# A change to a kernel

A Trainium2 kernel in Tile. Each change is traced through the code before it is run; then its result is given, and at the end why.

## The inputs

From the reference program:

~~~python
D_MODEL = 1024
BATCH = 1
SEQ = 256
DEPTH = 1
FOURIER_GROUPS = 4
FOURIER_GROUP_DIM = 128
D_FOURIER = FOURIER_GROUPS * FOURIER_GROUP_DIM
D_CONV = D_MODEL
CONV_WIDTH = 3
N_BRANCHES = 2
D_IN_PROJ = D_FOURIER + 3 * D_CONV + N_BRANCHES * D_MODEL
N_EXPERTS = 16
EC_CAPACITY = 2
D_EXPERT = 2048
N_MOD = 6
RMS_EPS = 1e-6
PLE_DIM = 256
EPS = 1e-6
LRU_WIDTH = 1024
LRU_BLOCKS = 8
LRU_BLOCK = LRU_WIDTH // LRU_BLOCKS
LRU_CONV = 4
LRU_C = 8.0
N_HEADS = 8
HEAD_DIM = 128
N_KV_HEADS = 2
GROUP = N_HEADS // N_KV_HEADS
ATTN_WIDTH = N_HEADS * HEAD_DIM
KV_WIDTH = N_KV_HEADS * HEAD_DIM
IDX_HEADS = 8
IDX_DIM = 64
TOPK_MAX = 256
Q_BLOCK = 128
N_BUCKETS = 32
MAX_DISTANCE = 128
D_FF = 3072
FFN_CONV = 3
IN_SPLITS = (LRU_WIDTH, LRU_WIDTH, ATTN_WIDTH, KV_WIDTH, KV_WIDTH,
             IDX_HEADS * IDX_DIM, IDX_DIM, IDX_HEADS, D_MODEL, D_MODEL)
IN_WIDTH = sum(IN_SPLITS)
DEPTH_3 = 2
N_MIXERS = 3
HEAD_DIM_3 = 64
N_HEADS_3 = D_MODEL // HEAD_DIM_3
D_FF_3 = 2816
def setup_inputs(seed=0):
    out = dict(first_inputs(seed))
    for name, value in second_inputs(seed + 1).items():
        if name != "x":
            out[name + "_2"] = value
    for name, value in third_inputs(seed + 2).items():
        if name != "x":
            out[name + "_3"] = value
    return out
def setup_inputs(seed=0):
    import zlib
    import numpy as np
    out = dict(_drawn_inputs(seed))
    spreads = {}
    factors = {'g_norm_mix': 3.415,
     'b_gate': 7.129,
     'g_norm_moe': 4.852,
     'b_router': 8.0,
     'lru_conv_b_2': 3.728,
     'lru_ba_2': 8.0,
     'lru_bx_2': 8.0,
     'q_norm_2': 7.429,
     'k_norm_2': 7.9,
     'ffn_conv_b_2': 8.0,
     'ple_norm_2': 6.779,
     'ffn1_norm_3': 8.0,
     'mix_norm_3': 8.0,
     'ffn2_norm_3': 8.0,
     'nsa_ck_pe_3': 8.0,
     'swa_sinks_3': 166.33,
     'final_norm_3': 186.408,
     'nsa_cv_pe_3': 8.0}
    for name, (base, spread) in spreads.items():
        noise = np.random.default_rng([zlib.crc32(name.encode()), seed]).standard_normal(out[name].shape)
        drawn = base * np.exp(spread * noise) if base else spread * noise
        out[name] = jnp.asarray(drawn.astype(out[name].dtype))
    for name, factor in factors.items():
        out[name] = (out[name] * factor).astype(out[name].dtype)
    return out
~~~

## The kernel

This version passes the check below. Parts that the changes do not touch are left out, as marked.

~~~python
from contextlib import ExitStack
import numpy as np
import concourse.bass as bass
import concourse.tile as tile
from concourse import mybir
F32 = mybir.dt.float32
F32R = mybir.dt.float32r
AF = mybir.ActivationFunctionType
OP = mybir.AluOpType
AX = mybir.AxisListType
PSUM = bass.MemoryType.PSUM
P = 128
D = 1024
S = 256
# ... lines 15 to 28 left out
    pos, tile_i, at = {}, 0, 0
# ... lines 30 to 41 left out
    for name, (t, at, m) in pos.items():
        rows[t, at:at + m] = given[name].reshape(m, P)
    return rows
def host_constants():
# ... lines 46 to 66 left out
    diag = np.where(k <= q, 0.0, 1.0)
# ... lines 68 to 81 left out
class Stream:
    def __init__(self, kn, slots, wb, cap=4096):
        self.kn, self.cap, self.slots, self.wb = kn, cap, slots, wb
        self.units, self.chunks = [], []
        self.extra, self.extra_n = None, 0
        self.out_perm = self.out_extra = self.out_dense = self.busy = 0
        self.next_dma = self.next_prep = self.next_use = 0
        self.open = None
        self.phase = self.stop = None
        self.owed = []
    def slot(self, name, dt):
        return self.kn.slotp.tile([P, self.cap], dt, name=name, tag="slot", bufs=self.kn.SLOTS)
# ... lines 94 to 138 left out
        at = [i * nk // parts for i in range(parts + 1)]
# ... lines 140 to 157 left out
        kn = self.kn
# ... lines 159 to 191 left out
        kn = self.kn
# ... lines 193 to 242 left out
class Kern:
    SLOTS = 6
    WB = 3
    def __init__(self, ctx, tc, A, out, stages=(1, 2, 3)):
        self.tc, self.nc, self.A, self.out, self.stages = tc, tc.nc, A, out, stages
        nc = self.nc
        self.V, self.SC, self.G, self.T = nc.vector, nc.scalar, nc.gpsimd, nc.tensor
        self.slotp = ctx.enter_context(tc.tile_pool(name="slots", bufs=1))
        self.fx = ctx.enter_context(tc.tile_pool(name="fixed", bufs=1))
        self.ps = ctx.enter_context(tc.tile_pool(name="ps", bufs=1, space=PSUM))
        self.dram = ctx.enter_context(tc.tile_pool(name="scratch", bufs=1, space=bass.MemoryType.DRAM))
        ctx.enter_context(tc.manual_schedule())
        self.st = Stream(self, self.SLOTS, self.WB)
        self.late, self.tails = [], []
        self.fine = False
        self.clock = 0
        self.bgs = []
        self.norm = None
    def pool(self, name, side="left"):
        return self.tc.tile_pool(name=name, bufs=1, side=side, reuse_waits="tile")
# ... lines 263 to 266 left out
        return self.ps.tile([P, 512], F32, name=name, tag="A", bufs=8)
    psB = psA
    def mm(self, out, lhsT, rhs, start, stop):
        self.nc.tensor.matmul(out, lhsT, rhs, start=start, stop=stop, skip_group_check=True)
    def col(self, name, i):
        t, at, n = self.pos[name]
        assert i < n
        return self.PT[:, t * P + at + i:t * P + at + i + 1]
    def cols(self, name, i0=0, n=None):
        t, at, m = self.pos[name]
        n = m - i0 if n is None else n
        return self.PT[:, t * P + at + i0:t * P + at + i0 + n]
    def split(self, hi, lo, src, scale=None):
        if scale is None:
            self.SC.activation(hi, src, AF.Copy)
            self.V.tensor_tensor(lo, src, hi, op=OP.subtract)
        else:
            self.SC.activation(hi, src, AF.Copy, scale=scale)
            self.V.scalar_tensor_tensor(lo, src, scale, hi, op0=OP.mult, op1=OP.subtract)
# ... lines 286 to 290 left out
    def lin_fm(self, w, x, ps, start=True, stop=True, fs=(0, 1), cut=None):
        wh, wl = w
        xh, xl = x
        nk = wh.shape[1]
        whole = cut is None and stop
        for k0, k1 in self.cuts(nk, cut):
            for f in fs:
                o = ps[:, f * 256:(f + 1) * 256]
                c = slice(f * P, (f + 1) * P)
                if self.fine and cut is None and f == 1 and nk == 8:
                    self.tick()
                for k in range(k0, k1):
                    self.mm(o, wh[:, k, c], xh[:, k, :], start and k == 0 and (f == fs[0] or whole), False)
                    self.mm(o, wh[:, k, c], xl[:, k, :], False, False)
                    self.mm(o, wl[:, k, c], xh[:, k, :], False, stop and k == nk - 1)
    def lin_tm(self, w, x, ps, cut=None):
# ... lines 307 to 309 left out
        for k0, k1 in self.cuts(nk, cut):
            for t in range(2):
# ... lines 312 to 315 left out
                for k in range(k0, k1):
                    self.mm(o, xh[:, k, c], wh[:, k, :], k == 0 and (t == 0 or cut is None), False)
                    self.mm(o, xh[:, k, c], wl[:, k, :], False, False)
                    self.mm(o, xl[:, k, c], wh[:, k, :], False, k == nk - 1)
    def after(self, f):
        self.late.append(f)
    def advance(self, n):
        todo, rest = self.late[:n], self.late[n:]
        keep = []
        self.late = []
        for f in todo:
            g = f if hasattr(f, "__next__") else f()
            if hasattr(g, "__next__"):
                try:
                    (self.tails if next(g) else keep).append(g)
                except StopIteration:
                    pass
        self.late = keep + rest + self.late
    def tick(self):
        self.clock += 1
        self.advance(len(self.late))
        for g in self.tails:
            next(g)
        self.late, self.tails = self.tails + self.late, []
# ... lines 340 to 342 left out
    def step(self, products, evac=None, now=False):
        if self.fine:
            products()
            if self.norm is not None:
                self.norm.pe_step()
            if now:
                for _ in evac():
                    pass
                evac = None
            self.tick()
            if evac is not None:
                g = evac()
                if g is not None:
                    next(g, None)
                    self.late.append(g)
            return
        n = len(self.late)
        self.clock += 2
        products()
        if self.norm is not None:
            self.st.settle()
            self.norm.pe_step()
        self.advance(n)
        if now:
            evac()
        elif evac is not None:
            self.late.append(evac)
        self.st.settle()
        for g in self.tails:
            next(g)
        self.late, self.tails = self.tails + self.late, []
        self.background()
# ... lines 375 to 380 left out
    def flush(self):
        while self.late or self.tails:
            self.late, self.tails = self.tails + self.late, []
            self.advance(len(self.late))
    def drain(self, g):
        while g in self.bgs:
            n = len(self.late)
            try:
                next(g)
            except StopIteration:
# ... lines 391 to 403 stand in the diff
        else:
            for f in range(2):
                kn.SC.activation(sq[:, f * 256:(f + 1) * 256], x2[:, f * 256:(f + 1) * 256], AF.Square, scale=self.gain(2 * self.n + f))
        if self.n == 3 and self.late:
            self.last = sq
        elif self.n:
            kn.G.tensor_tensor(self.acc, self.acc, sq, op=OP.add)
        self.n += 1
# ... lines 412 to 417 stand in the diff
                c = (i % 2) * 256 + t * P
                kn.mm(ps[:, t:t + 1], (self.acc, self.last)[i // 2][:, c:c + P], kn.ones[:, 0:1], i == 0, i == n - 1)
        return ps[:, 0:2]
    def root(self, m, n=D):
        kn = self.kn
        ms = kn.fx.tile([P, 2], F32, name="ms", tag="ms", bufs=2)
        kn.V.tensor_scalar(ms, m, 1.0 / n, EPS, op0=OP.mult, op1=OP.add)
        rc = kn.fx.tile([P, 2], F32, name="rc", tag="rc", bufs=4)
        kn.G.tensor_tensor(rc, ms, kn.nhalf[:, 0:2], op=OP.pow)
        return rc
    def columns(self):
        self.rc = self.root(self.mean())
    def rows(self, rc=None):
        kn = self.kn
        rc = self.rc if rc is None else rc
        ps = kn.psB("rps")
        for t in range(2):
            kn.mm(ps[:, t * P:(t + 1) * P], rc[:, t:t + 1].to_broadcast([P, P]), kn.ident, True, True)
        rb = kn.fx.tile([P, 256], F32, name="rb", tag="rb", bufs=2)
        kn.SC.activation(rb, ps[:, 0:256], AF.Copy)
        self.rb = rb
        return rb
# ... lines 440 to 445 stand in the diff
        self.state += 1
    @property
# ... lines 448 to 453 stand in the diff
        self.first.kn = kn
        self.state = self.n = 0
        self.owed = []
        self.ps = kn.psB("nps")
    def pair(self, x2):
        kn = self.kn
        sq = kn.fx.tile([P, 512], F32, name="nacc", tag="nacc", bufs=2)
        kn.SC.activation(sq, x2, AF.Square)
        self.owed.append((self.n, sq))
        self.n += 1
        if self.n < 3:
            self.add()
    def add(self):
        j, sq = self.owed.pop(0)
        for f in range(2):
            k = 2 * j + f
            for t in range(2):
                c = f * 256 + t * P
                self.kn.mm(self.ps[:, 2 * t:2 * t + 2], sq[:, c:c + P], self.sums[:, k, :], k == 0 and t == 0, k == 7)
    def columns(self):
        kn = self.kn
# ... lines 475 to 477 left out
        r1 = self.first.rc = self.root(m[:, 0])
        m2 = kn.fx.tile([P, 2], F32, name="m2", tag="ms", bufs=2)
        kn.V.tensor_tensor(m2, m[:, 1], r1, op=OP.mult)
        kn.V.tensor_tensor(m2, m2, r1, op=OP.mult)
        r2 = self.root(m2)
        self.rc = kn.fx.tile([P, 2], F32, name="r12", tag="rc", bufs=4)
        kn.V.tensor_tensor(self.rc, r1, r2, op=OP.mult)
    def rows(self, rc=None):
        kn = self.kn
        super().rows()
        rb = self.first.rows()
        def scale():
            for h in range(4):
                yield
                for k in (2 * h, 2 * h + 1):
                    kn.V.scalar_tensor_tensor(kn.xT[:, k, :], kn.xT[:, k, :], self.g1(k), rb, op0=OP.mult, op1=OP.mult)
        kn.bgs.append(scale())
class Next:
    def __init__(self, kn, gain, norm=None, at=None):
        self.kn, self.gain = kn, gain
        self.hi, self.lo = (kn.act("xgh"), kn.act("xgl")) if at is None else (at[:, 0], at[:, 1])
        self.norm = norm or Norm(kn)
    def pair(self, j):
        kn = self.kn
# ... lines 502 to 507 stand in the diff
def load_rows(kn, pool, t0, t1, q):
    rows = pool.tile([P, t1 - t0, P], F32, name=f"rows{t0}")
    n = kn.used[t0] if t1 == t0 + 1 else P
    q.dma_start(rows[:n], kn.A["rows"][t0:t1, :n, :].rearrange("t r p -> r t p"))
    for t in range(t0, t1):
        kn.rows[t] = rows[:, t - t0, :]
def setup(kn, pool):
    nc, A = kn.nc, kn.A
    kn.pos, n = row_layout()
    fx = kn.fx
    kn.used = [0] * n
    for t, at, m in kn.pos.values():
        kn.used[t] = at + m
    kn.rows = {}
    kn.xin = kn.bigp.tile([P, 2, D], F32, name="xin", tag="big")
# ... lines 523 to 526 left out
    kn.ident = fx.tile([P, P], F32, name="ident")
    nc.scalar.dma_start(kn.ident, A["const_ident"])
    kn.ones = fx.tile([P, 4], F32, name="ones")
    nc.vector.memset(kn.ones, 1.0)
    kn.nhalf = fx.tile([P, 8], F32, name="nhalf")
    nc.gpsimd.memset(kn.nhalf, -0.5)
    kn.PT = fx.tile([P, (n - 1) * P + kn.used[-1]], F32, name="PT")
    kn.identr = fx.tile([P, P], F32R, name="identr")
    kn.xT = fx.tile([P, 8, S], F32, name="xT")
def params(kn, t):
    ps = kn.psB("pt")
    n = kn.used[t]
    kn.T.transpose(ps[:, :n], kn.rows[t][:n, :], kn.ident[:n, :n])
    kn.V.tensor_copy(kn.PT[:, t * P:t * P + n], ps[:, :n])
def turn_x(kn):
    for j in range(4):
        ps = kn.psB("xps")
        for f in range(2):
            for t in range(2):
                kn.T.transpose(ps[:, f * 256 + t * P:f * 256 + (t + 1) * P], kn.xin[:, t, (2 * j + f) * P:(2 * j + f + 1) * P], kn.ident)
        kn.V.tensor_copy(kn.xT[:, 2 * j:2 * j + 2, :].rearrange("p a b -> p (a b)"), ps)
def flat(ap):
    return ap.rearrange("p a b -> p (a b)")
# ... lines 550 to 585 left out
def plan_experts(kn):
    st, A = kn.st, kn.A
    kn.ue = {}
    for e in range(16):
        for nm in ("w_gate_e", "w_up_e"):
            W = A[nm][0, e].rearrange("(c p i) n -> c p (i n)", p=P, i=2)
            for c in range(4):
                kn.ue[e, nm, c] = st.rows(2, 2, 2048, W[c])
        W = A["w_down_e"][0, e].rearrange("(c p i) n -> c p (i n)", p=P, i=4)
# ... lines 595 to 598 left out
class Blocks:
    def __init__(self, tiles):
        self.tiles = tiles
# ... lines 602 to 604 left out
def block_one(kn, outer):
    nc, A, st, V, SC, G = kn.nc, kn.A, kn.st, kn.V, kn.SC, kn.G
    modp = outer.enter_context(kn.pool("mods"))
    with ExitStack() as ctx:
# ... lines 609 to 612 left out
        def act(name, dt=F32R):
            return pool.tile([P, 8, S], dt, name=name, tag="act", bufs=6)
        def half_act(name):
            return pool.tile([P, 2, 2, S], F32R, name=name, tag="half", bufs=2)
# ... lines 617 to 623 left out
        def ada(c):
# ... lines 625 to 631 left out
            part = pool.tile([P, 512], F32, name="part", tag="part", bufs=2)
# ... lines 633 to 645 left out
        rc = nrm.root(ms)
# ... lines 647 to 678 left out
        def u_unit(j):
            ps = kn.psA()
            w = st.take(kn.u1["u", j])
            def evac():
# ... lines 683 to 759 left out
        for j in range(8):
            ps = kn.psA()
            w = st.take(kn.u1["g", j])
            def evac(ps=ps, j=j):
# ... lines 764 to 772 left out
        for j in range(4):
# ... lines 774 to 777 left out
            def half(pa=pa, ga=ga):
                V.tensor_tensor(flat(ga), pa, flat(ga), op=OP.mult)
            def evac(pb=None, j=j, ga=ga, gb=gb):
# ... lines 781 to 795 left out
    for j in range(4):
        ps = kn.psA()
        w = st.take(kn.u1["wo", j])
        def evac(ps=ps, j=j):
# ... lines 800 to 810 left out
class Route:
    def __init__(self, kn, outer, nrm, par):
        V = kn.V
        self.kn, self.nrm = kn, nrm
        self.ohp = outer.enter_context(kn.pool("ohp")).tile([P, 2, 512], F32, name="ohp")
        self.ctx = ExitStack()
        rp = self.pool = self.ctx.enter_context(kn.pool("route"))
        self.wa, br, self.iot = par
        self.af = af = rp.tile([P, 8], F32, name="af")
        V.tensor_scalar(af, kn.mod[:, 32:40], 1.0, None, op0=OP.add)
        V.tensor_tensor(af, af, kn.cols("g_norm_moe"), op=OP.mult)
        self.brow = rp.tile([P, 16], F32, name="brow")
        self.ab = rp.tile([P, 2, 8], F32, name="ab")
        ab0 = rp.tile([P, 16], F32, name="ab0")
        V.tensor_copy(ab0[:, 0:8], af)
        V.tensor_copy(ab0[:, 8:16], kn.mod[:, 24:32])
        self.pts = []
        self.lq = None
        def rows():
            ps = kn.psB("brps")
            for k in range(8):
                kn.mm(ps[0:16, 0:1], self.wa[:, k, :], kn.mod[:, 24 + k:25 + k], k == 0, k == 7)
            V.tensor_tensor(self.wa, self.wa, af[:, :, None].to_broadcast([P, 8, 16]), op=OP.mult)
            V.tensor_tensor(br, br, ps[0:16, 0:1], op=OP.add)
            yield
            ps = kn.psB("brps")
            kn.mm(ps[:, 0:16], br.to_broadcast([16, P]), kn.ident[0:16, 0:16], True, True)
            V.tensor_copy(self.brow, ps[:, 0:16])
        def order():
            ps = kn.psB("abT")
            kn.T.transpose(ps[0:16, 0:P], ab0, kn.ident)
            r16 = rp.tile([16, P], F32, name="r16")
            V.tensor_copy(r16, ps[0:16, 0:P])
            yield
            ps = kn.psB("abp")
            for f in range(2):
                for i in range(2):
                    kn.mm(ps[64 * f:64 * f + 64, 16 * i:16 * i + 16], r16.rearrange("r (m i) -> r i m", i=2)[:, i, :], kn.ident[0:16, 0:16], True, True)
            for f in range(2):
                o = slice(64 * f, 64 * f + 64)
                for n in range(2):
                    V.tensor_copy(self.ab[o, n, :].rearrange("p (c i) -> p c i", i=2),
                                  ps[o, 0:32].rearrange("p (i n c f) -> p n f c i", i=2, n=2, f=2)[:, n, f])
        kn.after(rows)
        kn.after(order)
    def pair(self, j):
        kn = self.kn
        if j == 0:
            self.lq = kn.psB("lq")
        if j == 3:
            self.nrm.columns()
        ps = kn.psA("htp")
        at = [(k, t) for k in (2 * j, 2 * j + 1) for t in range(2)]
        for k, t in at:
            kn.mm(self.lq[:, t * 16:(t + 1) * 16], kn.xT[:, k, t * P:(t + 1) * P], self.wa[:, k, :], k == 0 and t == 0, k == 7)
        for k, t in at:
            kn.T.transpose(ps[:, t * 256 + (k % 2) * P:t * 256 + (k % 2 + 1) * P], kn.xT[:, k, t * P:(t + 1) * P], kn.ident)
        self.pts.append(ps)
def experts(kn, route, outer, more):
    nc, A, st, V, SC, G = kn.nc, kn.A, kn.st, kn.V, kn.SC, kn.G
    mod, xT = kn.mod, kn.xT
    with ExitStack() as ctx:
        ohp = route.ohp
        with route.ctx:
            rp = route.pool
            rc = route.nrm.rc
# ... lines 877 to 948 left out
        acc = [kn.psA("moeacc") for _ in range(4)]
# ... lines 950 to 962 left out
        follow = kn.follow = None
        for e in range(16):
# ... lines 965 to 985 left out
            for c in range(4):
                ch = kn.ue[e, "w_down_e", c]
                w = st.view(ch)
                for h in range(2):
                    for i in range(4):
                        kn.mm(py[h][32 * i:32 * i + 32, :], hT[:, i, 32 * c:32 * c + 32], w[:, i, h * 512:(h + 1) * 512], c == 0, c == 3)
                st.free(ch)
            y = pool.tile([P, D], F32, name="y", tag="y", bufs=2)
            SC.activation(y[:, 0:512], py[0], AF.Copy)
# ... lines 995 to 998 left out
        if more:
            follow = kn.follow = Next(kn, lambda k: g12[:, k:k + 1], TwoNorms(kn, lambda k: kn.col("g_final", k), sums), xg)
        for j in range(4):
            for f in range(2):
                k = 2 * j + f
                V.scalar_tensor_tensor(xT[:, k, :], acc[j][:, f * 256:(f + 1) * 256], mod[:, 40 + k:41 + k], xT[:, k, :], op0=OP.mult, op1=OP.add)
            if follow is not None:
                follow.pair(j)
# ... lines 1007 to 1028 left out
def ffn(kn, plan, nx, gated, add, nxt, lend=0):
    st, sizes = kn.st, plan["sizes"]
    last = len(sizes) - 1
    hs, acc, cur = {}, None, {}
    follow = None
    for it in plan["order"]:
        if it[0] in ("gate", "up"):
# ... lines 1036 to 1039 left out
            if it[0] == "gate":
                cur["g"] = ps
                kn.step(lambda: kn.lin_fm(w, nx.x, ps, cut=(2, 4, 6) if p == 0 else None))
            else:
                if q == 0:
                    hs[g] = (kn.act("hh"), kn.act("hl")) if g != 1 else (kn.act2("hh"), kn.act2("hl"))
                def evac(p=p, q=q, g=g, pg=cur["g"], pu=ps):
                    o = slice(2 * q, 2 * q + 2)
                    t = yield from gated(p, pg, pu)
                    yield
                    kn.SC.activation(hs[g][0][:, o, :], t, AF.Copy)
                    kn.V.tensor_tensor(hs[g][1][:, o, :], t, hs[g][0][:, o, :], op=OP.subtract)
                kn.step(lambda: kn.lin_fm(w, nx.x, ps), evac)
        else:
            _, g, j, u = it
            if g == last - 1 and j == 0:
                st.slots -= lend
            if acc is None:
                acc = [kn.psA("acc") for _ in range(4)]
            if g == last and j == 0:
                kn.flush()
                follow = nxt()
            w = st.take(u)
            n = sizes[g]
            x = (hs[g][0][:, :n], hs[g][1][:, :n])
# ... lines 1065 to 1071 stand in the diff
    st = kn.st
    u = kn.u2 = {}
    W = kn.A["w_in_2"][0]
    kw = lambda a, b: W[:, a:b].rearrange("(k p) n -> p k n", p=P)
    o_ki = 4096
    u["ki"] = st.unit(3, 8, 256, [((0, P), (0, 64), kw(o_ki, o_ki + 64)), ((0, P), (64, 256), kw(o_ki, o_ki + 192))])
# ... lines 1078 to 1080 left out
def plan_two(kn):
# ... lines 1082 to 1086 left out
    W = A["w_in_2"][0]
    o_q, o_k, o_v, o_qi, o_ga, o_gb = 2048, 3072, 3328, 3584, 4168, 5192
    col = dict(q=(W, o_q), lx=(W, 0), lg=(W, 1024), ga=(W, o_ga), gb=(W, o_gb), qi=(W, o_qi), k=(W, o_k), v=(W, o_v), lb=(A["w_lru_br_2"][0], 0))
    def add(key):
        w, c = col[key[0] if isinstance(key, tuple) else key]
        u[key] = st.linear(ph, w, 0, 8, c + 256 * (key[1] if isinstance(key, tuple) else 0))
# ... lines 1093 to 1107 left out
    kn.ffn2 = plan_ffn(st, ph, A["w_up_2"][0], 3072, A["w_down_2"][0])
# ... lines 1109 to 1111 left out
def prepare_two(kn, pool):
    nc, A, V, SC = kn.nc, kn.A, kn.V, kn.SC
    fx = kn.fx
# ... lines 1115 to 1124 left out
    ps = kn.psB("t5")
    kn.mm(ps[0:8, 0:384], rbt, oh, True, True)
# ... lines 1127 to 1130 left out
    kn.t5 = scr
    sp = kn.sp4 = fx.tile([P, 8], F32, name="sp4")
# ... lines 1133 to 1135 left out
    SC.activation(t[0], t[0], AF.Sigmoid, scale=-1.0)
    V.tensor_scalar(t[1], t[0], -1.0, 2.0, op0=OP.mult, op1=OP.add)
    V.reciprocal(t[1], t[1])
    V.tensor_tensor(t[0], t[0], t[1], op=OP.mult)
    V.tensor_tensor(t[1], t[0], t[0], op=OP.mult)
    V.tensor_scalar(t[2], t[1], 1.0 / 17, 1.0 / 15, op0=OP.mult, op1=OP.add)
    for n in (13, 11, 9, 7, 5, 3, 1):
        V.tensor_tensor(t[2], t[2], t[1], op=OP.mult)
        V.tensor_scalar(t[2], t[2], 1.0 / n, None, op0=OP.add)
    V.tensor_tensor(t[2], t[2], t[0], op=OP.mult)
    V.tensor_scalar(t[3], lam, -1.0, 0.0, op0=OP.mult, op1=OP.max)
    V.scalar_tensor_tensor(sp, t[2], 2.0, t[3], op0=OP.mult, op1=OP.add)
    V.tensor_scalar(sp, sp, 4.0, None, op0=OP.mult)
def mixer_two(kn, nx):
    nc, A, st, V, SC, G = kn.nc, kn.A, kn.st, kn.V, kn.SC, kn.G
    u = kn.u2
    xT, act = kn.xT, kn.act
    with ExitStack() as ctx:
        pool = ctx.enter_context(kn.pool("two"))
        def ring(name, tag, bufs, dt=F32):
# ... lines 1156 to 1160 left out
        norm = nx.norm
        kn.norm = norm
        p3 = lambda ps: ps.rearrange("p (a b) -> p a b", a=2)
        def unit(key, products, evac=None, x=None, **kw):
# ... lines 1165 to 1213 left out
        def recurrence():
            for q in range(4):
# ... lines 1216 to 1219 left out
                pss = []
# ... lines 1221 to 1288 left out
        def bias_rows(g):
            W = h4("W4")
            nc.gpsimd.dma_start(W, bass.AP(tensor=kn.t5.tensor, offset=kn.t5.offset + 4 * g * P * 384 + 127, ap=[[383, P], [P * 384, 4], [1, S]]))
            return W
        def index():
            todo = [(t, hp) for t in range(2) for hp in range(4)]
            pend = []
            while todo or pend:
                now = []
# ... lines 1298 to 1321 left out
        def part(g, t):
# ... lines 1323 to 1329 left out
            pss = []
# ... lines 1331 to 1388 left out
        unit("ki", kn.lin_fm, ki_evac, cut=4)
        for j in range(2):
            unit(("qi", j), kn.lin_fm, qi_evac(j))
        V.tensor_tensor(rc2, norm.rc, norm.rc, op=OP.mult)
        att = attention()
        kn.bgs.append(att)
        unit(("lx", 0), kn.lin_fm, lx_evac(0))
        unit("k", kn.lin_tm, head_norm(flat(kT), kn.col("k_norm_2", 0)))
# ... lines 1397 to 1400 left out
        def sig_evac(dst, j):
            def run(ps):
                m = dst[:, 2 * j:2 * j + 2, :]
                V.tensor_tensor(m, p3(ps), norm.rb2, op=OP.mult)
                yield
                SC.activation(flat(m), flat(m), AF.Sigmoid)
            return run
        def q_unit(j):
            unit(("q", j), kn.lin_tm, head_norm(flat(qT[:, 2 * j:2 * j + 2, :]), kn.col("q_norm_2", 0)))
        for key in u["middle"]:
            n, j = key if isinstance(key, tuple) else (key, 0)
            if n == "lx":
                unit(key, kn.lin_fm, lx_evac(j))
            elif n == "q":
                q_unit(j)
            elif n == "v":
                unit(key, kn.lin_tm, v_evac)
            else:
                unit(key, kn.lin_fm, sig_evac(m1, j))
        yh, yl = act("yh"), act("yl")
        for j in range(4):
            def lg_evac(ps, j=j):
                o = slice(2 * j, 2 * j + 2)
# ... lines 1424 to 1426 left out
                V.tensor_tensor(p3(t), p3(ps), norm.rb2, op=OP.mult)
# ... lines 1428 to 1431 left out
                G.tensor_tensor(t, t, flat(ua[:, o, :]), op=OP.mult)
                SC.activation(yh[:, o, :], p3(t), AF.Copy)
                yield
                V.tensor_tensor(yl[:, o, :], p3(t), yh[:, o, :], op=OP.subtract)
            unit(("lg", j), kn.lin_fm, lg_evac)
        gb = None
        for key in u["later"]:
            n, j = key
            if n == "lb":
                if j == 0:
                    kn.flush()
                def lb_evac(ps, j=j):
                    m = flat(m1[:, 2 * j:2 * j + 2, :])
                    V.tensor_tensor(m, ps, m, op=OP.mult)
                unit(key, kn.lin_fm, lb_evac, x=(yh, yl))
            else:
                if gb is None:
                    gb = act("gb", F32)
                unit(key, kn.lin_fm, sig_evac(gb, j))
# ... lines 1451 to 1454 left out
        for j in range(4):
            def evac(ps, j=j):
                o = slice(2 * j, 2 * j + 2)
                t = ring("mt", "k2", 4)
                V.tensor_tensor(t, ps, flat(gb[:, o, :]), op=OP.mult)
                V.tensor_tensor(t, t, flat(m1[:, o, :]), op=OP.add)
                kn.split(mh[:, o, :], ml[:, o, :], p3(t))
# ... lines 1462 to 1468 stand in the diff
    for j, un in enumerate(units):
        w = kn.st.take(un)
        ps = kn.psA()
        def evac(ps=ps, j=j):
            o = flat(kn.xT[:, 2 * j:2 * j + 2, :])
            kn.V.tensor_tensor(o, ps, o, op=OP.add)
            follow.pair(j)
        kn.step(lambda: kn.lin_fm(w, x, ps, cut=6 if j == 0 else None), evac)
    kn.flush()
def ffn_two(kn, nx):
    V, SC, G = kn.V, kn.SC, kn.G
    with ExitStack() as ctx:
        kn.open_act2(ctx)
        pool = ctx.enter_context(kn.pool("ffn2"))
        kn.norm = nx.norm
        p3 = lambda ps: ps.rearrange("p (a b) -> p a b", a=2)
        def gated(p, pg, pu):
            rb2 = nx.norm.rb2
# ... lines 1487 to 1492 left out
            for f in range(2):
                SC.activation(t[:, f, :], g[:, f, 2:258], AF.Copy, scale=kn.col("ffn_conv_w_2", 48 + 2 * p + f))
            yield
            for f in range(2):
                k = 2 * p + f
                for i in (1, 0):
                    V.scalar_tensor_tensor(t[:, f, :], g[:, f, i:i + 256], kn.col("ffn_conv_w_2", 24 * i + k), t[:, f, :], op0=OP.mult, op1=OP.add)
                SC.activation(t[:, f, :], t[:, f, :], AF.Gelu_apprx_tanh, bias=kn.col("ffn_conv_b_2", k))
# ... lines 1501 to 1509 stand in the diff
    pin = pool.tile([P, 2, 256], F32, name="pin")
    nc.gpsimd.dma_start(pin, A["p_2"][0, 0].rearrange("(t p) n -> p t n", p=P))
    kn.pT = [pool.tile([P, 2, S], F32R, name=f"pT{i}") for i in range(2)]
    def run():
        for _ in range(4):
            yield
        ps = kn.psB("pT")
        for f in range(2):
            for t in range(2):
                kn.T.transpose(ps[:, f * 256 + t * P:f * 256 + (t + 1) * P], pin[:, t, f * P:(f + 1) * P], kn.ident)
        yield
        kn.split(*kn.pT, ps.rearrange("p (a b) -> p a b", a=2))
    kn.bgs.append(run())
def ple_two(kn, nx, nxt):
    nc, A, st, V, SC, G = kn.nc, kn.A, kn.st, kn.V, kn.SC, kn.G
    u = kn.u2
    with ExitStack() as ctx:
        pool = ctx.enter_context(kn.pool("ple"))
        p3 = lambda ps: ps.rearrange("p (a b) -> p a b", a=2)
        sg = pool.tile([P, 8, S], F32, name="sg")
        kn.norm = nx.norm
        for j in range(4):
            w = st.take(u["pg", j])
            ps = kn.psA()
            def evac(ps=ps, j=j):
                t = sg[:, 2 * j:2 * j + 2, :]
                V.tensor_tensor(t, p3(ps), nx.norm.rb2, op=OP.mult)
                SC.activation(t, t, AF.Sigmoid)
            kn.step(lambda: kn.lin_fm(w, nx.x, ps, cut=(2, 4, 6) if j == 0 else None), evac)
        follow = nxt()
        wh, wl = st.take(u["pp"])
        for j in range(4):
            ps = kn.psA()
            def evac(ps=ps, j=j):
                o = slice(2 * j, 2 * j + 2)
                V.tensor_tensor(sg[:, o, :], p3(ps), sg[:, o, :], op=OP.mult)
                V.tensor_tensor(kn.xT[:, o, :], kn.xT[:, o, :], sg[:, o, :], op=OP.add)
                if j:
                    follow.pair(j - 1)
            c = slice(j * 256, (j + 1) * 256)
            kn.step(lambda: kn.lin_fm((wh[:, :, c], wl[:, :, c]), kn.pT, ps), evac, now=True)
        follow.pair(3)
        kn.flush()
    return follow
def plan_three(kn):
# ... lines 1555 to 1557 left out
    u = kn.u3 = {}
    for i in range(2):
        u["f1", i] = plan_ffn(st, ph, A["ffn1_w_gu_3"][i], 2816, A["ffn1_w_down_3"][i])
        if i == 0:
            W = A["nsa_w_in_3"][0]
# ... lines 1563 to 1569 left out
        else:
            W = A["swa_w_in_3"][0]
# ... lines 1572 to 1579 left out
def swiglu(kn, plan, nx, nxt, lend=0):
    V, SC, G = kn.V, kn.SC, kn.G
    with ExitStack() as ctx:
        kn.open_act2(ctx)
        pool = ctx.enter_context(kn.pool("ffn3"))
        kn.norm = nx.norm
        p3 = lambda ps: ps.rearrange("p (a b) -> p a b", a=2)
        def gated(p, pg, pu):
            rb2 = nx.norm.rb2
            t = pool.tile([P, 2, S], F32, name="t", tag="t", bufs=3)
            V.tensor_tensor(t, p3(pg), rb2, op=OP.mult)
            tu = pool.tile([P, 2, S], F32, name="tu", tag="tu", bufs=3)
            V.tensor_tensor(tu, p3(pu), rb2, op=OP.mult)
            SC.activation(t, t, AF.Silu)
# ... lines 1594 to 1602 stand in the diff
    u, act = kn.u3, kn.act
    nsa = i == 0
    ns = 2 if nsa else 1
    with ExitStack() as ctx:
        kn.open_act2(ctx)
        pool = ctx.enter_context(kn.pool("three"))
        norm = nx.norm
        kn.norm = norm
        kn.fine, kn.idle = True, False
        def ring(name, tag, bufs, dt=F32):
# ... lines 1613 to 1630 left out
        def transposed(d, n, h0s):
            pss = []
            for h0 in h0s:
                ps = kn.psB("tn")
                for h in range(2):
                    for t in range(2):
                        c = (t * n + h0 + h) * P
                        kn.T.transpose(ps[:, h * 256 + t * P:h * 256 + (t + 1) * P], d[:, c:c + P], kn.ident)
                pss.append(ps.rearrange("p (h t) -> p h t", h=2))
            return pss
        def turned(d, n, put):
            last = None
            for h0 in range(0, n, 2):
                if last:
                    put(h0 - 2, last)
                last = transposed(d, n, (h0,))[0]
                yield
            put(n - 2, last)
        def twice():
            return pool.tile([P, 1024], F32, name="rd", tag="rd", bufs=2)
        def rope(ps, n, rc):
            x = ring("rx", "rk", 4)
            for t in range(2):
                c = slice(t * 256, t * 256 + n * 64)
                SC.activation(x[:, c], ps[:, c], AF.Copy, scale=rc[:, t:t + 1])
            yield
            v = lambda a: a.rearrange("p (t c) -> p t c", t=2)[:, :, 0:n * 64].rearrange("p t (h d) -> p t h d", d=64)
            b = lambda lo, hi: tab[:, :, None, lo:hi].to_broadcast([P, 2, n, hi - lo])
            y, z = ring("ry", "rk", 4), ring("rz", "rk", 4)
            x4, y4, z4 = v(x), v(y), v(z)
            G.tensor_tensor(y4[:, :, :, 0:32], x4[:, :, :, 32:64], b(64, 96), op=OP.mult)
            G.tensor_tensor(y4[:, :, :, 32:64], x4[:, :, :, 0:32], b(96, 128), op=OP.mult)
# ... lines 1663 to 1670 left out
        def q_evac(j):
            def run(ps):
                if "rcq" not in box:
                    box["rcq"] = keep("rcq", [P, 2])
                    V.tensor_scalar(box["rcq"], norm.rc, 0.125, None, op0=OP.mult)
# ... lines 1676 to 1686 left out
        def k_evac(n, c0):
            def run(ps):
# ... lines 1689 to 1694 left out
                KH, KL = box["K"]
                def put(b, p3):
                    hi = KH[:, b:b + 2, c0:c0 + 256]
# ... lines 1698 to 1708 left out
        if nsa:
# ... lines 1710 to 1729 left out
            def compress(d, which):
                pss = transposed(d, 4, (0, 2))
# ... lines 1732 to 1855 left out
        def scores():
            for n, (j, t) in enumerate(parts):
# ... lines 1858 to 1860 left out
                KH, KL = box["K"]
# ... lines 1862 to 1868 left out
                def scale(j=j, t=t, nk=nk, Pt=Pt, sm=sm, nm=nm):
# ... lines 1870 to 1898 left out
                for a0 in range(0, 4, 2 if wide else 4):
                    pss = []
# ... lines 1901 to 1926 left out
        def values():
# ... lines 1928 to 1932 left out
            state = dict(po=None)
            pend, last, out = [], [], []
            def add(lhsT, T, first, end):
                for h in range(2):
                    kn.mm(state["po"][64 * h:64 * h + 64, 0:256], lhsT, T[:, 256 * h:256 * h + 256], first, end)
            while chunks or pend or last or out:
# ... lines 1939 to 1953 left out
                for c, T in last:
                    if c["first"]:
                        state["po"] = kn.psB("po")
                    j, t = c["j"], c["t"]
                    g = j if nsa else j // 2
                    if nsa and c["last"]:
                        add(vcz[:, j // 2, 2 * (j % 2) + t, :], box["T"][:, (j // 2) * 512:(j // 2 + 1) * 512], False, False)
                    add(vv[:, c["kb"], c["s"], g * 64:(g + 1) * 64], T, c["first"], c["last"])
                    if c["last"]:
                        out.append((c, state["po"]))
                last = Ts
                pend = []
                while len(pend) < (2 if kn.idle else 1) and chunks and len(soft) > chunks[0]["n"] and have["v"] == ns and (not nsa or have["cmp"] > chunks[0]["j"] // 2):
                    c = chunks.pop(0)
                    pt = kn.psB("pt")
                    for a in range(4):
                        kn.T.transpose(pt[:, a * P:(a + 1) * P], soft[c["n"]][:, a, c["s"], c["kb"] * P:(c["kb"] + 1) * P], kn.ident)
                    pend.append((c, pt))
                    have["pv"] += c["last"]
# ... lines 1973 to 1976 left out
        if nsa:
            def v_evac(s):
                def run(ps):
                    for t in range(2):
                        SC.activation(vv[:, t, s - 1, :], ps[:, t * 256:(t + 1) * 256], AF.Copy, scale=norm.rc[:, t:t + 1])
                    have["v"] += 1
                return run
            def gt_evac(ps):
                g = ring("gt", "rk", 4)
                SC.activation(g[:, 0:256], ps[:, 0:256], AF.Copy)
                yield
                pg = kn.psB("pg")
                for t in range(2):
                    kn.T.transpose(pg[:, t * P:(t + 1) * P], g[:, t * P:(t + 1) * P], kn.ident)
                yield
                for t in range(2):
                    SC.activation(gts[:, t, :], pg[:, t * P + 80:(t + 1) * P], AF.Sigmoid, scale=norm.rc[:, t:t + 1])
# ... lines 1994 to 1996 left out
            for key in u["order", 0]:
# ... lines 1998 to 2003 left out
                elif n == "gt":
                    unit(key, lambda w, x, ps, cut: kn.lin_fm(w, x, ps, fs=(0,)), gt_evac)
                elif n == "k":
# ... lines 2007 to 2009 left out
        else:
            def kv_evac(ps):
                for t in range(2):
                    SC.activation(vv[:, t, 0, :], ps[:, t * 256 + P:t * 256 + 256], AF.Copy, scale=norm.rc[:, t:t + 1])
# ... lines 2014 to 2019 left out
        kn.idle = True
        def until(c, n):
            while have[c] < n:
                kn.tick()
                st.ahead(4)
        follow = None
# ... lines 2026 to 2032 stand in the diff
                st.ahead(1)
                st.settle()
                st.stop = st.next_prep
            m = 1 if j == 3 else 2
            for c in range(0, 4, m):
                pss = [kn.psA("wo") for _ in range(m)]
                def evac(pss=pss, j=j, c=c):
                    if j < 3:
                        yield
                    for d, ps in enumerate(pss, c):
                        o = flat(kn.xT[:, 2 * d:2 * d + 2, :])
                        V.tensor_tensor(o, ps, o, op=OP.add)
                        if j == 3 and d:
                            follow.pair(d - 1)
                kn.step(lambda: [kn.lin_fm(tuple(a[:, :, d * 256:(d + 1) * 256] for a in (wh, wl)), x, ps) for d, ps in enumerate(pss, c)], evac, now=j == 3)
        follow.pair(3)
        st.stop = None
        st.back()
        for f in (maxima, run, front):
            kn.bgs.remove(bgs[f])
        assert not kn.bgs
        kn.flush()
        kn.fine = False
    return follow
# ... lines 2057 to 2080 stand in the diff
    kn.st.pump()
    with kn.pool("start") as pool:
        setup(kn, pool)
        params(kn, 0)
        load_rows(kn, pool, 1, len(kn.used), kn.nc.gpsimd)
        params(kn, 1)
        kn.SC.activation(kn.identr, kn.ident, AF.Copy)
        turn_x(kn)
        for _ in prepare_two(kn, pool):
            pass
    nx = Next(kn, gain, at=kn.bigp.tile([P, 2, 8, S], F32R, name="xg", tag="big"))
# ... lines 2092 to 2098 stand in the diff
        y = pool.tile([P, 2, D], F32, name="yo")
        for t in range(2):
            for q in range(2):
# ... lines 2102 to 2111 stand in the diff
        kn = Kern(ctx, tc, A, out, stages)
        if 1 in stages:
            plan_one(kn)
        if "e" in stages:
            plan_experts(kn)
# ... lines 2117 to 2123 left out
        nx = None
        big = ExitStack()
        kn.big = ctx.enter_context(big)
        kn.bigp = big.enter_context(kn.pool("big", "right"))
        if 1 in stages:
            with ExitStack() as outer:
                route = block_one(kn, outer)
                if "e" in stages:
                    experts(kn, route, outer, 2 in stages)
                    nx = kn.follow
        open_act()
        kn.st.phase = 3
        kn.st.pump()
        if 2 in stages:
            if nx is None:
                nx = start_at(kn, lambda k: kn.col("mix_norm_2", k))
            nx = mixer_two(kn, nx)
            big.close()
# ... lines 2142 to 2148 stand in the diff
            return block_three(kn, nx)
        dump(kn)
_INS = ["x", "c", "w_ada", "b_ada", "g_norm_mix", "w_in", "b_gate", "w_fourier", "w_conv", "w_conv_out", "w_o",
        "g_norm_moe", "w_router", "b_router", "w_gate_e", "w_up_e", "w_down_e", "g_final", "p_2", "mix_norm_2",
        "w_in_2", "lru_conv_w_2", "lru_conv_b_2", "lru_wa_2", "lru_ba_2", "lru_wx_2", "lru_bx_2", "lru_lambda_2",
        "q_norm_2", "k_norm_2", "rel_bias_2", "w_lru_br_2", "w_attn_br_2", "w_out_2", "ffn_norm_2", "w_up_2",
        "ffn_conv_w_2", "ffn_conv_b_2", "w_down_2", "ple_norm_2", "w_ple_gate_2", "w_ple_proj_2", "ffn1_norm_3",
        "ffn1_w_gu_3", "ffn1_w_down_3", "mix_norm_3", "ffn2_norm_3", "ffn2_w_gu_3", "ffn2_w_down_3", "nsa_w_in_3",
        "nsa_ck_pe_3", "nsa_ck_w1_3", "nsa_ck_w2_3", "nsa_cv_pe_3", "nsa_cv_w1_3", "nsa_cv_w2_3", "nsa_w_out_3",
        "swa_w_in_3", "swa_sinks_3", "swa_w_out_3", "final_norm_3"]
_OUTS = [((1, 256, 1024), "float32")]
def kernel(**inputs):
# ... lines 2161 to 2170 left out
    outs = [nc.dram_tensor(f"out_{i}_dram", s, mybir.dt.from_np(np.dtype(d)), kind="ExternalOutput").ap() for i, (s, d) in enumerate(_OUTS)]
# ... lines 2172 to 2175 left out
~~~

## The check

Each version is built for the chip and then run in the instruction-level simulator with its race detector on. The run must end, and the outputs must be finite and agree with the reference within bounds. A version can fail by a data race, a semaphore race, a deadlock, NaN or inf, wrong values, a read of memory that it has not written, or a refusal by the build. The simulator fills memory that was never written with NaN and refuses most reads of bytes that still belong to an earlier tile. Tile gives a tile its slot at its first write; tiles of one tag take their slots in the order in which the code first writes them, while other ready work may be reordered; a deadlock over slots is found when the kernel is built.

## Change 1, to the kernel above

~~~diff
--- before.py
+++ after.py
@@ -391,13 +391,29 @@
                 self.bgs.remove(g)
             self.advance(n)
 class Norm:
-    def __init__(self, kn, gain=None, late=False):
-        self.kn, self.gain, self.late, self.last = kn, gain, late, None
+    def __init__(self, kn, gain=None, late=False, wants="cr", fold=False):
+        self.kn, self.gain, self.late, self.last, self.wants, self.fold = kn, gain, late, None, wants, fold
         self.acc = kn.fx.tile([P, 512], F32, name="nacc", tag="nacc", bufs=2)
         self.n = 0
-        self.state = 0
+        self.state = -1 if fold else 0
+    def part(self, x1, f):
+        kn = self.kn
+        a = self.acc[:, 0:256]
+        if f == 0:
+            kn.G.tensor_tensor(a, a, self.acc[:, 256:512], op=OP.add)
+            self.sq = kn.fx.tile([P, 512], F32, name="nsq", tag="nsq", bufs=1)
+        sq = self.sq[:, f * 256:(f + 1) * 256]
+        kn.SC.activation(sq, x1, AF.Square)
+        if f and self.late:
+            self.last = sq
+        else:
+            kn.G.tensor_tensor(a, a, sq, op=OP.add)
     def pair(self, x2):
         kn = self.kn
+        if self.n == 3 and self.fold:
+            for f in range(2):
+                self.part(x2[:, f * 256:(f + 1) * 256], f)
+            return
         sq = self.acc if self.n == 0 else kn.fx.tile([P, 512], F32, name="nsq", tag="nsq", bufs=1)
         if self.gain is None:
             kn.SC.activation(sq, x2, AF.Square)
@@ -412,6 +428,11 @@
     def mean(self):
         kn = self.kn
         ps = kn.psB("nps")
+        if self.fold:
+            for i, a in enumerate((self.acc, self.last) if self.late else (self.acc,)):
+                for t in range(2):
+                    kn.mm(ps[:, t:t + 1], a[:, t * P:(t + 1) * P], kn.ones[:, 0:1], i == 0 and t == 0, i == self.late)
+            return ps[:, 0:2]
         for t in range(2):
             n = 4 if self.late else 2
             for i in range(n):
@@ -440,6 +461,8 @@
     def pe_step(self):
         if self.state == 0:
             self.columns()
+            if "r" not in self.wants:
+                self.kn.norm = None
         elif self.state == 1:
             self.rows()
             self.kn.norm = None
@@ -448,6 +471,7 @@
     def rb2(self):
         return self.rb[:, None, :].to_broadcast([P, 2, 256])
 class TwoNorms(Norm):
+    wants = "cr"
     def __init__(self, kn, g1, sums):
         self.kn, self.g1, self.sums = kn, g1, sums
         self.first = Norm.__new__(Norm)
@@ -502,6 +526,13 @@
         for k in (2 * j, 2 * j + 1):
             kn.split(self.hi[:, k, :], self.lo[:, k, :], kn.xT[:, k, :], self.gain(k))
         self.norm.pair(flat(kn.xT[:, 2 * j:2 * j + 2, :]))
+    def part(self, k):
+        kn = self.kn
+        kn.split(self.hi[:, k, :], self.lo[:, k, :], kn.xT[:, k, :], self.gain(k))
+        if self.norm.fold:
+            self.norm.part(kn.xT[:, k, :], k % 2)
+        elif k % 2:
+            self.norm.pair(flat(kn.xT[:, k - 1:k + 1, :]))
     @property
     def x(self):
         return self.hi, self.lo
@@ -1065,7 +1096,16 @@
             def evac(j=j):
                 add(j, acc[j])
                 follow.pair(j)
-            kn.step(lambda: kn.lin_fm(w, x, acc[j], start=g == 0, stop=g == last), evac if g == last else None, now=g == last and j == 3)
+            def half(f):
+                kn.lin_fm(w, x, acc[3], start=False, fs=(f,))
+                if f == 0:
+                    kn.advance(len(kn.late))
+                add(3, acc[3], f)
+                follow.part(6 + f)
+            if g == last and j == 3:
+                kn.step(lambda: [half(f) for f in range(2)])
+            else:
+                kn.step(lambda: kn.lin_fm(w, x, acc[j], start=g == 0, stop=g == last), evac if g == last else None)
     kn.flush()
     return follow
 def plan_two_first(kn):
@@ -1462,7 +1502,7 @@
             unit(("ab", j), kn.lin_fm, evac, x=(box["o"][:, 0], box["o"][:, 1]))
         st.back()
         kn.flush()
-        follow = Next(kn, lambda k: kn.col("ffn_norm_2", k))
+        follow = Next(kn, lambda k: kn.col("ffn_norm_2", k), Norm(kn, wants="r", fold=True))
         project_out(kn, [u["wo", j] for j in range(4)], (mh, ml), follow)
     return follow
 def project_out(kn, units, x, follow):
@@ -1501,9 +1541,10 @@
             yield
             G.tensor_tensor(t, t, tu, op=OP.mult)
             return t
-        def add(j, ps):
+        def add(j, ps, f=None):
             o = flat(kn.xT[:, 2 * j:2 * j + 2, :])
-            V.tensor_tensor(o, ps, o, op=OP.add)
+            c = slice(0, 512) if f is None else slice(f * 256, (f + 1) * 256)
+            V.tensor_tensor(o[:, c], ps[:, c], o[:, c], op=OP.add)
         return ffn(kn, kn.ffn2, nx, gated, add, lambda: Next(kn, lambda k: kn.col("ple_norm_2", k)))
 def ple_input(kn, pool):
     nc, A = kn.nc, kn.A
@@ -1594,9 +1635,10 @@
             yield
             G.tensor_tensor(t, t, tu, op=OP.mult)
             return t
-        def add(j, ps):
+        def add(j, ps, f=None):
             o = flat(kn.xT[:, 2 * j:2 * j + 2, :])
-            V.scalar_tensor_tensor(o, ps, 0.5, o, op0=OP.mult, op1=OP.add)
+            c = slice(0, 512) if f is None else slice(f * 256, (f + 1) * 256)
+            V.scalar_tensor_tensor(o[:, c], ps[:, c], 0.5, o[:, c], op0=OP.mult, op1=OP.add)
         return ffn(kn, plan, nx, gated, add, nxt, lend)
 def mixer_three(kn, nx, i):
     nc, A, st, V, SC, G = kn.nc, kn.A, kn.st, kn.V, kn.SC, kn.G
@@ -2026,7 +2068,7 @@
         for j in range(4):
             until("out", 2 * j + 2)
             if j == 3:
-                follow = Next(kn, lambda k: kn.col("ffn2_norm_3", 8 * i + k))
+                follow = Next(kn, lambda k: kn.col("ffn2_norm_3", 8 * i + k), Norm(kn, wants="r", fold=True))
             wh, wl = st.take(u["wo", i, j])
             x = (box["o"][:, 0, 2 * j:2 * j + 2], box["o"][:, 1, 2 * j:2 * j + 2])
             if j == 3:
@@ -2057,24 +2099,48 @@
 class Last:
     def __init__(self, kn):
         self.kn = kn
-        self.norm = Norm(kn, late=True)
+        self.norm = Norm(kn, late=True, fold=True)
+        self.diag = kn.act("diag", F32).rearrange("p a s -> p (a s)")[:, 0:8 * P].rearrange("p (k n) -> p k n", k=8)
+        for k in range(8):
+            kn.SC.activation(self.diag[:, k, :], kn.ident, AF.Copy, scale=kn.col("final_norm_3", k))
     def pair(self, j):
         kn = self.kn
         self.norm.pair(flat(kn.xT[:, 2 * j:2 * j + 2, :]))
+    def part(self, k):
+        self.norm.part(self.kn.xT[:, k, :], k % 2)
     def finish(self):
         kn = self.kn
         kn.norm = None
-        for k in range(8):
-            kn.SC.activation(kn.xT[:, k, :], kn.xT[:, k, :], AF.Copy, scale=kn.col("final_norm_3", k))
+        y = kn.act("yo", F32).rearrange("p a s -> p (a s)").rearrange("p (t d) -> p t d", t=2)
+        o = kn.out.rearrange("b (t p) d -> p (b t) d", p=P)
+        pss = {}
+        def turn(k, t):
+            q = k // 4
+            if k % 4 == 0:
+                pss[q, t] = kn.psB("ops")
+            kn.mm(pss[q, t][:, (k % 4) * P:(k % 4 + 1) * P], kn.xT[:, k, t * P:(t + 1) * P], self.diag[:, k, :], True, True)
+        for k in range(4):
+            turn(k, 0)
         self.norm.columns()
-        dump(kn, self.norm.rc)
+        rc = self.norm.rc
+        for t, q in ((0, 0), (1, 0), (0, 1), (1, 1)):
+            if (t, q) != (0, 0):
+                for k in range(4 * q, 4 * q + 4):
+                    turn(k, t)
+            c = slice(q * 512, (q + 1) * 512)
+            if t:
+                kn.V.tensor_scalar(y[:, t, c], pss[q, t], rc[:, t:t + 1], None, op0=OP.mult)
+                kn.nc.sync.dma_start(o[:, t, c], y[:, t, c])
+            else:
+                kn.SC.activation(y[:, t, c], pss[q, t], AF.Copy, scale=rc[:, t:t + 1])
+                kn.nc.scalar.dma_start(o[:, t, c], y[:, t, c])
 def block_three(kn, nx):
     for i in range(2):
-        nx = swiglu(kn, kn.u3["f1", i], nx, lambda: Next(kn, lambda k: kn.col("mix_norm_3", 8 * i + k)), 1 - i)
+        nx = swiglu(kn, kn.u3["f1", i], nx, lambda: Next(kn, lambda k: kn.col("mix_norm_3", 8 * i + k), Norm(kn, wants="c")), 1 - i)
         kn.big.close()
         nx = mixer_three(kn, nx, i)
         nx = swiglu(kn, kn.u3["f2", i], nx,
-                    (lambda: Next(kn, lambda k: kn.col("ffn1_norm_3", 8 + k))) if i == 0 else (lambda: Last(kn)))
+                    (lambda: Next(kn, lambda k: kn.col("ffn1_norm_3", 8 + k), Norm(kn, wants="r", fold=True))) if i == 0 else (lambda: Last(kn)))
     nx.finish()
 def start_at(kn, gain):
     kn.st.phase = 3
@@ -2092,7 +2158,7 @@
     for j in range(4):
         nx.pair(j)
     return nx
-def dump(kn, rc=None):
+def dump(kn):
     kn.V.tensor_copy(kn.xT[:, 0, 0:1], kn.xT[:, 0, 0:1])
     with kn.pool("dump") as pool:
         o = kn.out.rearrange("b (t p) d -> p (b t) d", p=P)
@@ -2102,10 +2168,7 @@
                 ps = kn.psB("ops")
                 for i in range(4):
                     kn.T.transpose(ps[:, i * P:(i + 1) * P], kn.xT[:, 4 * q + i, t * P:(t + 1) * P], kn.ident)
-                if rc is None:
-                    kn.SC.activation(y[:, t, q * 512:(q + 1) * 512], ps, AF.Copy)
-                else:
-                    kn.SC.activation(y[:, t, q * 512:(q + 1) * 512], ps, AF.Copy, scale=rc[:, t:t + 1])
+                kn.SC.activation(y[:, t, q * 512:(q + 1) * 512], ps, AF.Copy)
             kn.nc.sync.dma_start(o[:, t, :], y[:, t, :])
 def build(tc, A, out, stages=(1, "e", 2, 3)):
     with ExitStack() as ctx:
@@ -2142,7 +2205,7 @@
             with kn.pool("plein") as pool:
                 ple_input(kn, pool)
                 nx = ffn_two(kn, nx)
-                nx = ple_two(kn, nx, lambda: Next(kn, lambda k: kn.col("ffn1_norm_3", k)))
+                nx = ple_two(kn, nx, lambda: Next(kn, lambda k: kn.col("ffn1_norm_3", k), Norm(kn, wants="r", fold=True)))
         if 3 in stages:
             if 2 not in stages:
                 nx = start_at(kn, lambda k: kn.col("ffn1_norm_3", k))
~~~

### Trace

1. Diff in order.
- `Norm.__init__`: gains `wants` and `fold`; `fold` starts `state` at -1.
- `Norm.part` (new): touches the `nacc` and `nsq` tiles.
- `Norm.pair`: in fold mode the fourth pair goes to `part`.
- `mean`: fold branch into the `nps` bank.
- `pe_step`: clears `kn.norm` after columns if no "r" is wanted.
- `TwoNorms.wants`: class attribute.
- `Next.part`: one column block of split and squares.
- `ffn`: last down product cut into two halves on bank `acc[3]`.
- `mixer_two`, wo loop of `mixer_three`, `ple_two`, `block_three`: new Norm arguments.
- Both `add`s: optional half.
- `Last`: `diag` and `yo` from the `act` tag, gain applied on the PE, two output queues.
- `dump`: loses `rc`.

2. Fold arithmetic. Pairs 0, 1, 2 leave n = 3 and acc as 512 columns: 0:256 holds the even blocks, 256:512 the odd ones. `part(f=0)` adds the upper half onto `a = acc[:, 0:256]`, squares block 6 into sq[0:256] and adds it. `part(f=1)` squares block 7 into sq[256:512] and adds it, or keeps it as `last` when late. All eight blocks are counted once. The GpSimd additions are elementwise on one partition range, so each Q7 core reads only its own partitions, and Tile adds the dependencies on the ScalarE squares.

3. Is `nsq`, bufs=1, reused too early? The tile from pair 2 is read by the GpSimd add already issued. The part tile comes next, and in the late case no other `nsq` follows before `mean`. Closed.

4. `mean`, not late: i = 0, t = 0 has start True and stop `0 == False`, True. t = 1 has start False. The Trainium skill's page on PSUM says a first matmul clears the bits of the whole bank on the quadrants written, and a later one without the flag overwrites where the bit is clear. Column 1 is therefore overwritten, not added to old data. Late: (0,0) start, (0,1), (1,0) adds, (1,1) adds, and stop is `1 == True`. Column 0 keeps its bit, since only one start is issued. Values are right.

5. Is `rb` ready for its first reader when `state` starts at -1? In `ffn_two` and `swiglu`, step 1 (gate 0) moves -1 to 0 with no evac. Step 2 (up 0) runs columns, then appends the evac. Step 3 sets n = 1, runs `products()`, then `pe_step` runs `rows()` and writes `rb`, then `advance(n)` starts the evac, which reads `nx.norm.rb2`. `rows` precedes the reader in the same step. The exact order list is not printed, but an up uses `cur["g"]`, so a gate precedes it. Even a later up would only help.

6. `wants="c"` goes to `mixer_three`. Its first step runs columns and sets `kn.norm = None`. Printed evacs read `norm.rc` (`rcq`, `vv`, `gts`); none reads `rb2`. Some lines are left out, including 1613 to 1630, and cannot be judged. `TwoNorms` skips the base constructor, but the class attribute supplies `wants`. Its own `pair` and `columns` never read `fold`.

7. Default Norm through `Next.part`, as for `ple_norm_2`: part(6) only splits; part(7) splits and calls `pair(xT[:, 6:8])` with n = 3 and fold False. This is the old path. `ple_two` starts it at state 0: columns in step 0, rows in step 1 before evac 0.

8. Last down step, g = last, j = 3. Entering, late holds evac(2). `half(0)` issues the f = 0 products with start False; earlier groups left the bits of the bank set. `kn.advance(len(kn.late))` runs evac(2), hence `follow.pair(2)`, so n = 3 before `part(6)`. After products, the outer `advance(n)` with a stale n slices a shorter list, harmlessly. Evac(2) is a plain function, so it cannot be run twice.

9. Are the halves indexed alike? `lin_fm` writes `ps[:, f*256:(f+1)*256]`, `add` uses that same c, and `flat(xT[:, 6:8])[:, c]` is block 6+f. Yes. `start=False` equals the former `start=g==0` for g = last, and `stop` defaults to True. The weight `w` is read by both halves before the step's `st.settle()`.

10. Does VectorE reading the lower half of `acc[3]` collide with the PE writing the upper half? The same bank and quadrants are touched, which the PSUM page calls a collision unless guarded by bank. Both accesses go through the one tile, and Tile serializes two engines on one bank within a tensor: the f = 1 matmuls wait for the read. That read depends only on work issued earlier, so there is no cycle.

11. `Last.__init__` takes one `act` tile and `finish` another; a `Next` in that place takes two. The diag write on ScalarE comes right after `kn.flush()`, when every gate and up product, and the readers of earlier `hh`/`hl`, are issued. Only hs[last] is live. The slot that `xgh` would take has no reader still to be issued, apart from being wanted one step sooner. No wait points forward. The bufs count of that tag is left out.

12. Size and contents: [P, 8, S] is 2048 floats. `diag` uses the first 1024, all eight blocks written in full by `AF.Copy` of `ident` with a [P,1] scale. `yo` as (t d) with d = 1024 fits exactly.

13. Finish by hand. `turn(0..3, 0)` fills pss[0,0]. Trip (1,0): pss[0,1] from k 0..3. Trip (0,1): pss[1,0] from k 4..7. Trip (1,1): pss[1,1]. Each matmul gives out[token, n] = sum over d of x[d,token]·g[d]·I[d,n], the gained transpose. Both operands are F32 in SBUF and the output is 128 columns of one bank. Repeated starts clear bits only, not finished columns. Squares were of unscaled xT, and xT is no longer scaled in place, so nothing double-counts.

14. Is `rc` there before its readers? `columns()` precedes the loop. Five banks are taken in `finish` out of eight, each with its reader in order. VectorE and ScalarE read PSUM into disjoint quarters of `y`, and the DMAs from sync and scalar write disjoint quarters of the output. Together (t, q) covers all four. Tile supplies the wait from each quarter's write to its DMA.

15. Call sites: `dump(kn, rc)` has no caller left; the remaining one is `dump(kn)`. `Last.part` exists for `follow.part`, and `mixer_three` calls only `pair`, which handles fold at n = 3.

16. Weighing. No fault followed from a printed line. The riskiest new access is the VectorE read of `acc[3]` between the halves, closed by Tile's bank-level ordering on that one tile. After it comes the early write of `diag`, closed by `kn.flush()` before `nxt()`. What stays uncertain is the unprinted use of `rb2` in `mixer_three` and the `act` slot count. The forecast is a pass.

Verdict before the run: it passes the check (chance of passing: 85 in 100).

### Result

The version passed the check.

## Why change 1 passed

A near version deadlocked:

~~~text
DeadlockException: Deadlock detected!
Tile nsq_20762 (needed by I-20763, InstActivation from kernel.py::419) is waiting for a slot of tag 'nsq' (without tag= or offset=, a tile's tag is its name) of pool 'fixed' (bufs=1); all of that tag's slots are held by nsq_20738.
If the tiles on a line above must be live at the same time, raise bufs= for their tag or give some of them another tag.
  line 2233, in kernel: with tile.TileContext(nc) as tc:
~~~

From that version to this one:

~~~diff
--- before.py
+++ after.py
@@ -1099,4 +1099,6 @@
             def half(f):
                 kn.lin_fm(w, x, acc[3], start=False, fs=(f,))
+                if f == 0:
+                    kn.advance(len(kn.late))
                 add(3, acc[3], f)
                 follow.part(6 + f)
~~~

The riskiest place is the last down product. On entering it, `self.late` still holds the evac of j = 2, whose `follow.pair(2)` writes an `nsq` tile. In `half(0)`, `kn.advance(len(kn.late))` issues that evac before `follow.part(6)`. Pair 2's `nsq` is therefore written and read by its GpSimd add before `part` first writes its own tile.

The near version lacks those two lines. Both halves run inside `products()`, so `part(6)` and `part(7)` come first and `self.advance(n)` reaches `pair(2)` afterwards. Its `kn.SC.activation(sq, x2, AF.Square)` is the blamed activation: it needs nsq_20762 while nsq_20738 holds the only slot.

The message does not name the norm. It is likely that of `Last`: with `late=True`, `self.last = sq` keeps the tile alive until `mean()` in `finish()`, which is issued after `pair(2)`. The first tile cannot be released before that read, and the read lies behind the activation that waits.

Deciding rule, from the message and the code: with bufs=1, no access of one tile may lie behind the next tile's first write.

Not run: without `late`, the slot would come free, but `part(6)` would fold `self.acc[:, 256:512]` before pair 2 added block 5's squares there. `mean()` reads only the lower half, so block 5 would be lost.

On a chip. No chip run of this version is shown, and a pass in the simulator leaves that open.

The trace in hindsight. The forecast was right, and step 8 decided it: the inner `kn.advance` runs evac(2) before `part(6)`. Step 3 says "no other `nsq` follows before `mean`", which is true only because of the line found in step 8; the two steps were never joined. Step 8 gives the effect as n = 3, though `part` does not read `n`; what matters is the order of tiles and of the fold. Step 16 ranked the VectorE read of `acc[3]` first, while the demonstrated danger was the `nsq` order.

Steps 5, 6 and 11 rested partly on left-out lines (the ffn order, `rb2` readers in `mixer_three`, the `act` slot count). The pass settles those doubts for this build and simulator run only.

To carry over. When deferred work is bypassed by doing a step's evacuation inside its products, check that the queued earlier evacuation is issued first, especially where both write tiles of a bufs=1 tag and one is kept for a later read.
